# A change to a kernel

A Trainium2 kernel in raw Bass. Each change is traced through the code before it is run; then its result is given, and at the end why.

## The inputs

From the reference program:

~~~python
D_MODEL = 1024
BATCH = 1
SEQ = 512
DEPTH = 2
N_MIXERS = 2
HEAD_DIM_A = 64
DIL_GROUPS = ((128, 1), (512, 4), (2048, 16))
HEADS_PER_GROUP_A = 6
N_HEADS_A = HEADS_PER_GROUP_A * len(DIL_GROUPS)
WIDTH_A = N_HEADS_A * HEAD_DIM_A
N_BUCKETS = 32
T5_MAX_DISTANCE = 1024
N_HEADS_B = 16
QK_NOPE_DIM = 64
QK_ROPE_DIM = 32
V_HEAD_DIM = 64
Q_LORA_RANK = 256
KV_LORA_RANK = 128
WIDTH_B = N_HEADS_B * V_HEAD_DIM
IN_B = Q_LORA_RANK + KV_LORA_RANK + QK_ROPE_DIM + WIDTH_B
ROPE_THETA = 10000.0
Q_BLOCK = 128
DEPTH_A = (DEPTH + N_MIXERS - 1) // N_MIXERS
DEPTH_B = DEPTH // N_MIXERS
DEEPNORM_ALPHA = (2.0 * DEPTH) ** 0.25
DEEPNORM_BETA = (8.0 * DEPTH) ** -0.25
LN_EPS = 1e-5
RMS_EPS = 1e-6
NEG_INF = -1e30
N_META = 16
D_RNN = D_MODEL
LRU_HEADS = 16
LRU_HEAD_DIM = D_RNN // LRU_HEADS
CONV_A = 4
LRU_C = 8.0
D_CONV = D_MODEL
CONV_B = 3
N_GROUPS = 4
EXPERTS_PER_GROUP = 8
N_EXPERTS = N_GROUPS * EXPERTS_PER_GROUP
TOP_K = 2
D_EXPERT = D_MODEL // 2
BLK = 128
def setup_inputs(seed=0):
    out = dict(first_inputs(seed))
    for name, value in second_inputs(seed + 1).items():
        if name != "x":
            out[name + "_2"] = value
    return out
def setup_inputs(seed=0):
    import zlib
    import numpy as np
    out = dict(_drawn_inputs(seed))
    spreads = {}
    factors = {'c': 2.848,
     'rel_bias': 8.0,
     'ada_b': 8.0,
     'a_w_in': 4.845,
     'a_w_out': 6.33,
     'b_w_in': 2.958,
     'b_q_norm': 8.0,
     'b_w_uq': 8.0,
     'b_kv_norm': 8.0,
     'b_w_out': 2.967,
     'lru_conv_b_2': 3.353,
     'lru_b_a_2': 41.419,
     'lru_b_i_2': 21.352,
     'moe_b_group_2': 5.532,
     'moe_b_expert_2': 17.858}
    for name, (base, spread) in spreads.items():
        noise = np.random.default_rng([zlib.crc32(name.encode()), seed]).standard_normal(out[name].shape)
        drawn = base * np.exp(spread * noise) if base else spread * noise
        out[name] = __import__('jax').numpy.asarray(drawn.astype(out[name].dtype))
    for name, factor in factors.items():
        out[name] = (out[name] * factor).astype(out[name].dtype)
    return out
~~~

## The kernel

This version passes the check below. Parts that the changes do not touch are left out, as marked.

~~~python
from collections import deque
from contextlib import ExitStack
import numpy as np
import concourse.bass as bass
from concourse import mybir
F32 = mybir.dt.float32
BF16 = mybir.dt.bfloat16
I32 = mybir.dt.int32
U32 = mybir.dt.uint32
ALU = mybir.AluOpType
ACT = mybir.ActivationFunctionType
AX = mybir.AxisListType
P = 128
D = 1024
# ... lines 15 to 17 left out
META = 16
TM = META + S
# ... lines 20 to 33 left out
SCALE_B = float(QW) ** -0.5
# ... lines 35 to 48 left out
LN_EPS = 1e-5
# ... lines 50 to 65 left out
        step = dil // 4 if g == 2 else 1
# ... lines 67 to 107 left out
TURN = {k: n for n, k in enumerate(STREAM)}
# ... lines 109 to 150 left out
    after = [[order[i - 1]] if i else [] for i in range(len(order))]
# ... lines 152 to 154 left out
def with_router(out, l, order, hold=False):
# ... lines 156 to 207 left out
def build(nc, a, out):
    with ExitStack() as ctx:
        def sb(name, shape, dt=F32):
            return ctx.enter_context(nc.sbuf_tensor(name, shape, dt))
        def sem(name):
            return ctx.enter_context(nc.semaphore(name))
# ... lines 214 to 217 left out
        ident = sb("ident", [P, P])
        ones = sb("ones", [P, P])
        before = sb("before", [P, P], BF16)
# ... lines 221 to 227 left out
        spec = sb("spec", [P, 64])
        eps_col = spec[:, 63:64]
# ... lines 230 to 244 left out
        gates = arena[:, 25584:25594].rearrange("p (k t) -> p k t", k=2)
        ps = ctx.enter_context(nc.psum_tensor("ps", [P, 8, 512], F32))
        def at(o, n):
            return arena[:, o:o + n]
        X = at(0, 5 * D).rearrange("p (t d) -> p t d", d=D)
        HT = at(6144, DC * TM).rearrange("p (c t) -> p c t", t=TM)
        R0 = 10368
# ... lines 252 to 280 left out
        oT_b = HT[:, :, META:TM]
        yT = at(R0, DC * TM).rearrange("p (c t) -> p c t", t=TM)
        sT = at(R0 + 4224, 2 * TM).rearrange("p (c t) -> p c t", t=TM)
        fold_meta = at(R0 + 7920, META)
# ... lines 285 to 307 left out
        yin = [at(R0 + 2 * D * i, 2 * D).rearrange("p (k d) -> p k d", k=2) for i in range(5)]
# ... lines 309 to 335 left out
        block_hot = at(M0 + 1856, 10 * NBLK).rearrange("p (i b) -> p i b", b=NBLK)
        ovt = at(M0 + 5632, NOVER * NE)[0:1].rearrange("p (j e) -> p j e", e=NE)
        column_no = at(R0 + 14976, P)
        block_no = at(R0 + 15104, NBLK)
        assign_no = at(R0 + 15160, 10)
        part_no = at(R0 + 15170, 1)
        ovf = at(RT + 1250, NOVER + 1)
        prow = at(R0, P)
        prow2 = at(R0 + 128, P)
        brow = at(R0 + 256, 1536).rearrange("p (g i) -> p g i", g=3)
        bsel = at(R0 + 1792, 1536).rearrange("p (g i) -> p g i", g=3)
        relb = at(R0 + 3328, 18)
# ... lines 348 to 354 stand in the diff
        bvec = dram("bias_vectors", [HPG, 3, 512])
        x1_d = dram("x1_rows", [S, D])
        h_d = [dram(f"h_rows{l}", [(TM, S)[l], D]) for l in range(2)]
        ya_d = [dram(f"assignment_rows{l}", [2 * (TM, S)[l], D]) for l in range(2)]
        ya_half = [y.rearrange("r (h d) -> (r h) d", h=2) for y in ya_d]
        slab_landed = [sem(f"slab_landed{i}") for i in range(SLABS)]
        proj_done = sem("proj_done")
        proj_free = [sem(f"proj_free{i}") for i in range(2)]
        prow_set, prow_in, prow2_in = sem("prow_set"), sem("prow_in"), sem("prow2_in")
        first_act, first_vec = sem("first_act"), sem("first_vec")
        consts_in, numbers_set, hot_ready = sem("consts_in"), sem("numbers_set"), sem("hot_ready")
        rot_in = sem("rot_in")
# ... lines 367 to 388 left out
        route_ready = sem("route_ready")
        fac_in, fac_exp = sem("fac_in"), sem("fac_exp")
        s_ready, root_ready = sem("s_ready"), sem("root_ready")
        lam_a, lam_b = sem("lam_a"), sem("lam_b")
        rw_in, h_out = sem("rw_in"), sem("h_out")
        pg_in, pg_exp, onehot_ready, tok_ready = (sem(n) for n in ("pg_in", "pg_exp", "onehot_ready", "tok_ready"))
        order_ready, above_ready = sem("order_ready"), sem("above_ready")
        xe_landed = [sem(f"xe_landed{i}") for i in range(2)]
        xt_done, xet_copied, xet_half = sem("xt_done"), sem("xet_copied"), sem("xet_half")
        gu_ready, tanh_ready, hs_ready, tg_ready, hb_ready, y_ready, yo_ready = (
            sem(n) for n in ("gu_ready", "tanh_ready", "hs_ready", "tg_ready", "hb_ready", "y_ready", "yo_ready"))
        zg_ready, gate_done = sem("zg_ready"), sem("gate_done")
        yo_sent = [sem(f"yo_sent{i}") for i in range(2)]
        yin_in = [sem(f"yin_in{t}") for t in range(5)]
        alpha_done, scale_ready = sem("alpha_done"), sem("scale_ready")
        comb_done = sem("comb_done")
        gate_diags, summed_tile, bank_stats, row_scaled = (sem(n) for n in ("gate_diags", "summed_tile", "bank_stats", "row_scaled"))
        row_done = [sem(f"row_done{t}") for t in range(NT)]
        ov = [{n: sem(f"over_{n}{l}") for n in ("w", "x", "xt", "xc", "g", "t", "z", "hs", "tg", "h", "y", "yo", "out")}
              for l in range(2)]
        out_sent = sem("out_sent")
        weights_summed, tokens_summed = sem("weights_summed"), sem("tokens_summed")
        seven_done, first_kept, seven_read = sem("seven_done"), sem("first_kept"), sem("seven_read")
        rows_gated = sem("rows_gated")
        def slab(turn):
            s = SLOT[turn]
            return ring[:, s * SLAB:(s + 1) * SLAB] if s < RING else at((R0 + 8576, 8192, 4096)[s - RING], SLAB)
        def bank(name):
            return 2 * (JOB[name] % 2)
        def tokens(tile):
            return slice(0, META) if tile == 4 else slice(META + P * tile, META + P * (tile + 1))
        def rows_of(tile):
            return META if tile == 4 else P
        LN_TILES = [(l, t) for l, ts in ((0, range(4)), (1, range(4)), (2, ORDER_C), (3, (4, 0, 1, 2, 3)),
# ... lines 423 to 428 left out
        COMBINED = {k: i for i, k in enumerate(k for k in LN_TILES if k[0] in (3, 5))}
# ... lines 430 to 433 left out
        def first_bank(t, h):
            return ps[:, 4 + 2 * (t % 2) + (h if t < 2 else 0), :]
# ... lines 436 to 450 left out
        def turned_pair(n):
            return ps[:, 0:2, :].rearrange("p b (c t) -> p (b c) t", t=P)[:, :, 0:n]
        def turn_bank(n, h):
            return ps[:, 4 + 2 * (n % 2) + h, :]
# ... lines 455 to 536 left out
        def tail(t, i):
            c = tail_at(t) + i
            return spec[:, c:c + 1]
        def tail_rows(t):
            return ps[:, 2 * (t - 1):2 * t, :].rearrange("p b f -> p (b f)") if t in (1, 2) else X[:, t, :]
# ... lines 542 to 548 left out
        def token_parts():
            return [HT[:, 4 * h:4 * h + 4, META - 2 + SH * n:META - 2 + SH * (n + 1)] for h in range(2) for n in range(2)]
        def seven_bank(j, i):
            return ps[:, (SEVEN * j + i + 4) % 8, 0:SH]
# ... lines 553 to 555 left out
        def _(sp):
# ... lines 557 to 561 left out
            def experts(l):
                chosen, first = {}, TURN[("expert", l, (0, 0))]
                for _, _, (at_, w) in expert_stream(l):
# ... lines 565 to 573 left out
                    if turn == first + RING:
                        sp.wait_ge(*((yT_ready, DC) if l == 0 else (seven_done, SEVEN * len(SC_PAIRS))))
                    if turn == first + RING + 1:
                        done(sp, f"router{l}_3")
                    if turn == first + RING + 2:
# ... lines 579 to 581 left out
                if l == 0:
                    for turn in range(first + 3 * NE, first + 3 * NE + 2):
                        dense(turn)
                o, base = ov[l], first + RING - 1
# ... lines 586 to 603 left out
                for t in ((4, 0, 1, 2, 3), range(NT))[l]:
                    r = rows_of(t)
                    sp.dma_start(yin[t][0:r], ya_d[l][2 * P * t:2 * P * t + 2 * r, :].rearrange("(p k) d -> p k d", k=2))\
                      .then_inc(yin_in[t], 16)
# ... lines 608 to 615 left out
            for t in range(5):
                sp.wait_ge(yin_in[t], 16)
# ... lines 618 to 620 left out
            for t in (0, 1, 2, 3):
                for h in range(2):
                    sp.wait_ge(row_done[t], h + 1)
                    sp.dma_start(out[0, P * t:P * (t + 1), 512 * h:512 * h + 512], X[:, t, 512 * h:512 * h + 512]).then_inc(out_sent, 16)
            sp.wait_ge(out_sent, 128)
        @block.tensor
        def _(pe):
            count = [0]
            def begin(name, ahead=0):
# ... lines 630 to 633 left out
                return ps[:, 2 * (n % 2), :], ps[:, 2 * (n % 2) + 1, :]
# ... lines 635 to 641 left out
            def turn_tile(k, t):
                n = TURNED[(k, t)]
                r = rows_of(t)
                for h in range(2):
# ... lines 646 to 651 left out
                    for c in range(4):
                        f = P * (4 * h + c)
                        ins = pe.transpose(b[:, r * c:r * c + r], X[0:r, t, f:f + P], ident[0:r, 0:r])
                    ins.then_inc(turned, 1)
            def first_turn(t, h):
# ... lines 657 to 660 left out
                for c in range(4):
                    f = P * (4 * h + c)
                    ins = pe.transpose(first_bank(t, h)[:, P * c:P * (c + 1)], x_first[:, t, f:f + P], ident[:])
# ... lines 664 to 688 left out
            SPLIT = META + 3 * P
# ... lines 690 to 695 left out
            def start_early(jobs, k, t=2, lo=0, hi=SPLIT):
                for h in range(2):
                    pe.wait_ge(turn_copied[h], TURNED[(k, t)] + 1)
                for i, (name, turn, w, cols_, moving) in enumerate(jobs):
                    if lo == 0:
                        landed(pe, turn)
                        started[name] = begin(name, i)
                    chunk(started[name], w, cols_, moving, P, lo, hi)
# ... lines 704 to 707 left out
            WHOLE = (META, TM)
# ... lines 709 to 747 left out
            end(pe.transpose(b0[:, 0:NROWS], prow[0:NROWS, :], ident[0:NROWS, 0:NROWS]))
            def tables():
                pe.wait_ge(prow2_in, 16 * 5)
                b0, _ = begin("taps")
                end(pe.transpose(b0[:, 0:24 + LNROWS], prow2[0:24 + LNROWS, :], ident[0:24 + LNROWS, 0:24 + LNROWS]))
# ... lines 753 to 770 left out
            def mod_columns(i, b1):
                pe.wait_ge(mod_sum, i + 1)
                for m in range(4):
                    ins = pe.matmul(b1[:, 2 * m:2 * m + 2], mod_rows[i][:, P * m:P * (m + 1)], ident[:, 0:P:64], start=True, stop=True)
# ... lines 775 to 785 left out
            def first_queries():
# ... lines 787 to 790 left out
                for half in range(2):
                    pe.wait_ge(first_act, 2 * half + 2)
                    pe.wait_ge(first_vec, 2 * half + 2)
                    for c in range(2):
                        for k in range(4 * half, 4 * half + 4):
                            ins = pe.matmul(banks[c], w[:, k, P * c:P * (c + 1)], HT[:, k, META:TM], start=k == 0, stop=k == DC - 1)
                        if half:
                            end(ins)
            def qkv(g, i):
# ... lines 800 to 806 left out
                else:
                    n = i - 6
                    b0, _ = begin(f"qkv{g}_{i}")
                    lhs = [(HT[:, k, META + P * n:META + P * (n + 1)] if g == 0 else
                            HT[:, k, META + n:TM:4]) for k in range(DC)]
# ... lines 812 to 816 left out
            def rows_job(name):
# ... lines 818 to 820 left out
                for n in range(NT):
                    ins = pe.transpose(b0[0:HPG, P * n:P * (n + 1)], (negm if name[0] == "n" else den)[:, g, n, :], ident[:])
                end(ins)
            def scores_a(u):
# ... lines 825 to 831 left out
                for n in (n,) if g == 0 else range(NT):
# ... lines 833 to 835 left out
                    for i in range(2):
                        q, k = (x[g][64 * i:64 * i + 64, c, :] for x in (q_g, k_g))
                        ins = pe.matmul(ps[:, 4 + i, o:o + P * (k1 - k0)], q[:, t], k[:, P * k0:P * k1], start=True, stop=True)
# ... lines 839 to 843 left out
            def turn_probs(u, sp, width):
# ... lines 845 to 847 left out
                b = ps[:, (6, 1)[u % 2], :]
                for i in range(width // P):
                    ins = pe.transpose(b[:, P * i:P * (i + 1)], sp[u % 3][:, P * i:P * (i + 1)], ident[:])
                ins.then_inc(pt_ready, 1)
            def pv_a(u):
# ... lines 853 to 857 left out
                o = ps[:, (7, 3)[pair % 2], :]
# ... lines 859 to 863 left out
                for q, k, p, first, last in terms:
                    for i in range(2):
                        ins = pe.matmul(o[64 * i:64 * i + 64, q:q + P], v_g[g][:, k, HD * (h + i):HD * (h + i + 1)],
                                        pt_a[(u + i) % 4][:, p:p + P], start=first, stop=last)
# ... lines 868 to 915 left out
            for k in range(DC):
                i = ROPE * (k % 4)
                ins = pe.matmul(b0[i:i + ROPE, :], w[:, k, 3 * P:3 * P + ROPE], HT[:, k, META:TM], start=k < 4, stop=k >= 4)
# ... lines 919 to 969 left out
            def scores_b(u):
                h, t = unit_b(u)
                U = NUA + u
# ... lines 973 to 981 left out
                b = ps[:, 4 + U % 2, :]
                pe.matmul(b, qB[h % 4][0:QW, P * t:P * (t + 1)], kB[h % 4][0:QW, :], start=True, stop=True)\
                  .then_inc(scores_ready, 1)
            def pv_b(u, ks):
                h, t = unit_b(u)
                U = NUA + u
# ... lines 988 to 991 left out
                o = ps[:, (7, 3)[pair % 2], P * t:P * (t + 1)]
# ... lines 993 to 1053 left out
            def meta_out():
# ... lines 1055 to 1057 left out
                pe.matmul(b0[0:META, :], fold_meta, meta_parts[:, 0:512], start=True, stop=True).then_inc(half_out, 1)
                end(pe.matmul(b1[0:META, :], fold_meta, meta_parts[:, 512:D], start=True, stop=True))
# ... lines 1060 to 1087 left out
            def turn_rows(rows, n):
                for c in range(DC):
                    o = P * (c % 4)
                    ins = pe.transpose(ps[:, c // 4, o:o + n], rows[0:n, c:D:DC], ident[0:n, 0:n])
                return ins
            def wide(w, j, rows_t, bank_):
                for k in range(DC):
                    for i in range(2):
                        ins = pe.matmul(ps[CAP * i:CAP * (i + 1), bank_, 256 * j:256 * (j + 1)], rows_t[:, k, :],
                                        w[:, k, 256 * i:256 * (i + 1)], start=k == 0, stop=k == DC - 1)
                return ins
            def turn_hidden(src, bank_):
                for c in range(2):
                    ins = pe.transpose(ps[:, bank_, P * c:P * (c + 1)], src[:, c:256:2], ident[:])
                return ins
            def down(w, hidden, bank_):
                for k in range(FC):
                    for i in range(2):
                        o = D * (k % 2) + 512 * i
                        ins = pe.matmul(ps[CAP * i:CAP * (i + 1), bank_, :], hidden[:, k // 2, k % 2, :], w[:, k // 2, o:o + 512],
# ... lines 1108 to 1165 left out
            def experts(l):
                pe.wait_ge(proj_free[0], (count[0] + 1) // 2)
                pe.wait_ge(proj_free[1], count[0] // 2)
                turn_pair(l, 0)
                for n in range(NBS):
                    block_in(l, n)
                    if n == 0:
                        turn_pair(l, 1)
                    if n:
                        block_out(l, n - 1)
                    block_turn(l, n)
                    if n % 2 and n + 3 < NBS:
                        turn_pair(l, (n + 3) // 2)
# ... lines 1179 to 1195 stand in the diff
            for name, turn, w, cols_, moving in first:
                feature_major(name, w, cols_, moving)
            b11, b12, b21, b22 = token_parts()
            t1, t2, t3, t4 = token_sum
            def seven_products(j):
                turns, a11, a12, a21, a22, s1, s2, s4 = weight_parts(j)
                for t in turns:
                    landed(pe, t)
                for i, (w, m, summed) in enumerate(((a11, b11, 0), (a12, b21, 0), (s2, t2, 2), (s1, t1, 1), (s4, b22, 0),
                                                    (a21, t3, 3), (a22, t4, 4))):
                    if i == 0 and j >= 2:
                        pe.wait_ge(seven_read, 6 * (j - 1))
# ... lines 1208 to 1221 left out
                    product(seven_bank(j, i), [(w[:, k, :], m[:, k, :]) for k in range(4)]).then_inc(seven_done, 1)
            for j in range(len(SC_PAIRS)):
                seven_products(j)
            turns = [TURN[("sc_out", 0, s)] for s in range(2)]
            for t in turns:
                landed(pe, t)
            pe.wait_ge(first_kept, len(SC_PAIRS))
            pe.wait_ge(seven_read, 6 * len(SC_PAIRS))
            parts_d = [(shaped(turns[k // 4], 4, D), k % 4) for k in range(DC)]
            start_out("outD_0", 0, 0, lambda k: zT[:, k, 0:P], parts_d, rows_gated)
            pe.wait_ge(rows_gated, DC)
            out_and_turn(5, range(NT), lambda t, middle: token_major(f"outD_{t}", t, lambda k: zT[:, k, P * t:P * (t + 1)], parts_d, middle),
# ... lines 1234 to 1251 stand in the diff
        O_LAST = {}
        for u, (g, h, n) in enumerate(UNITS_A):
            O_LAST[3 * g + h // 2] = u
        for p_ in range(8):
            O_LAST[9 + p_] = NUA + 8 * p_ + 7
        O_AT = {u: p_ for p_, u in O_LAST.items()}
        def halves(ap2):
            return ap2.rearrange("p (a b) -> p a b", a=2)
        def job_bank(name, n=512):
            return ps[:, bank(name), 0:n]
        def job_pair(name, n=512):
            return ps[:, bank(name):bank(name) + 2, 0:n]
# ... lines 1264 to 1270 left out
        def _(act):
            own = [0]
            def mark(ins):
                own[0] += 1
                ins.then_inc(act_own, 1)
# ... lines 1276 to 1281 left out
            act.activation(csilu[:, 0, :], cols[:, PROWS["c"]:PROWS["c"] + DC], ACT.Tanh, scale=0.5).then_inc(lam_a, 1)
            act.wait_ge(lam_b, 1)
            mark(act.activation(lamc[:, 1, :], lamc[:, 0, :], ACT.Exp, scale=-1.0))
# ... lines 1285 to 1293 left out
            def turn_copy(k, t):
                n = TURNED[(k, t)]
                r = rows_of(t)
                for h in range(2 if turned_whole(k, t) else 1):
                    act.wait_ge(turned, 2 * n + 1 + h)
                    src = turn_bank(n, h)
                    for c in range(4):
                        scale, bias = turn_scales(k, t, 4 * h + c)
                        ins = act.activation(HT[:, 4 * h + c, tokens(t)], src[:, r * c:r * (c + 1)], ACT.Identity, bias=bias, scale=scale)
# ... lines 1303 to 1307 left out
                    if i > lag:
                        turn_copy(k, order[i - 1 - lag])
                    deviation(l, t)
                    if lag and i == 2:
                        turn_copy(k, order[1])
                        lag = 0
                turn_copy(k, order[-1])
            def combined_and_turned(k, l, order):
                for i, t in enumerate(order):
                    deviation(l, t)
                    if i:
                        turn_copy(k, order[i - 1])
# ... lines 1320 to 1326 stand in the diff
                settle()
                mark(act.activation(squared, x, ACT.Square, bias=tail(t, 1), accum_out=tail(t, 2)))
                settle()
                act.activation(tail(t, 3), tail(t, 2), ACT.Sqrt, bias=eps_col, scale=1.0 / D).then_inc(sd_ready, 1)
            def bank_root(t):
                act.wait_ge(bank_stats, (1, 2, 0, 3)[t])
                act.activation(tail(t, 3), tail(t, 2), ACT.Sqrt, bias=eps_col).then_inc(sd_ready, 1)
            def rescaled(t):
                act.wait_ge(scale_ready, 5 + t + 1)
                act.activation(X[:, t, :], tail_rows(t), ACT.Identity, scale=tail(t, 4), bias=tail(t, 5)).then_inc(normed, 2)
            def deviation(l, t):
                n = LN[(l, t)]
                act.wait_ge(var_ready, n + 1)
                r, o = rows_of(t), 32 * (n % 2)
                act.activation(spec[0:r, o + 15:o + 16], spec[0:r, o + 14:o + 15], ACT.Sqrt).then_inc(sd_ready, 1)
# ... lines 1342 to 1348 stand in the diff
                for c in range(4):
                    k = 4 * h + c
                    ins = act.activation(HT[:, k, tokens(t)], first_bank(t, h)[:, P * c:P * (c + 1)], ACT.Identity,
                                         bias=mod[:, 0, k:k + 1], scale=mod[:, 0, 8 + k:9 + k])
                    if c == 2:
                        ins.then_inc(turn_copied[h], 1)
                    elif c < 3:
                        mark(ins)
                ins.then_inc(first_act, 1)
            for h in range(2):
                taken(act, f"mod0_{h}")
                taken(act, f"mod0_{h + 2}")
# ... lines 1361 to 1375 left out
            def silu_tanh(name, dst, n=512):
                done(act, name)
                act.activation(dst, job_bank(name, n), ACT.Tanh, scale=0.5).then_inc(silu_ready, 1)
            def pt_copy(U, pT):
# ... lines 1380 to 1383 left out
                act.activation(pT[U % 4][:, 0:w], ps[:, (6, 1)[U % 2], 0:w], ACT.Copy).then_inc(pt_copied, 1)
# ... lines 1385 to 1458 left out
            for u in range(NUB + 2):
                if u < NUB:
                    U = NUA + u
                    act.wait_ge(max_ready, U + 1)
                    act.wait_ge(pt_ready, U - 2)
                    act.activation(scores_sb[U % 3], ps[:, 4 + U % 2, :], ACT.Exp, bias=nmax[:, 4 + U % 4:5 + U % 4],
                                   scale=SCALE_B, accum_out=dsum[:, U % 4:U % 4 + 1]).then_inc(scores_read, 1)
# ... lines 1466 to 1476 left out
            def lru_decay(c):
                if c >= 2:
                    act.wait_ge(yT_ready, c - 1)
                for name, dst, hbias in ((f"ra_{c}", sT, 0), (f"ri_{c}", gx, 1)):
                    done(act, name)
                    free(act.activation(halves(dst[:, c % 2, :]), job_pair(name, 264), ACT.Tanh, scale=0.5,
                                        bias=half_b[:, hbias, c:c + 1]), name)
                taken(act, f"ra_{c}")
                mark(act.activation(root[:, c % 2, :], sT[:, c % 2, :], ACT.Tanh, scale=lamc[:, 0, c:c + 1], bias=lamc[:, 0, c:c + 1]))
                settle()
                act.activation(sT[:, c % 2, :], sT[:, c % 2, :], ACT.Exp, scale=lamc[:, 1, c:c + 1], bias=lamc[:, 1, c:c + 1])\
                   .then_inc(s_ready, 1)
                act.activation(root[:, c % 2, :], root[:, c % 2, :], ACT.Sqrt, scale=-1.0).then_inc(root_ready, 1)
            for c in range(DC):
# ... lines 1491 to 1495 left out
                act.activation(tB, tB, ACT.Tanh, scale=GELU_C).then_inc(gelu_th, 1)
# ... lines 1497 to 1506 left out
            def xet_copy(l, j):
# ... lines 1508 to 1512 left out
                for c in range(last):
                    ins = act.activation(xeT[J % 2][:, c, 0:n], turned_pair(n)[:, c, :], ACT.Identity, scale=row_cols[:, l, 0, c:c + 1],
# ... lines 1515 to 1518 left out
            def gate_tanh(B):
# ... lines 1520 to 1522 left out
                act.activation(zg[B % 2], ps[:, 2 + B % 2, 0:256], ACT.Tanh, scale=0.5).then_inc(tanh_ready, 1)
            def yo_copy(B):
# ... lines 1525 to 1527 left out
                act.activation(yo[B % 2], ps[:, 6 + B % 2, :], ACT.Copy).then_inc(yo_ready, 1)
            def experts(l):
# ... lines 1530 to 1543 left out
                with act.If(n_over > 0):
                    for j in range(NOVER):
                        with act.If(n_over > j):
                            act.wait_ge(o["xt"], j + 1)
                            for c in range(DC):
                                act.activation(xeT[0][:, c, 0:CAP], turned_pair(CAP)[:, c, :], ACT.Identity,
                                               scale=row_cols[:, l, 0, c:c + 1], bias=row_cols[:, l, 1, c:c + 1]).then_inc(o["xc"], 1)
                            act.wait_ge(o["g"], j + 1)
                            act.activation(zg[0], ps[:, 2, 0:256], ACT.Tanh, scale=0.5).then_inc(o["t"], 1)
# ... lines 1553 to 1557 left out
                            act.activation(yo[0], ps[:, 6, :], ACT.Copy).then_inc(o["yo"], 1)
# ... lines 1559 to 1565 left out
                mark(act.activation(adr[:, 0:nt, 0:NG], adr[:, 0:nt, 0:NG], ACT.Exp))
                act.activation(sm[:, 5, 0:nt], sm[:, 4, 0:nt], ACT.Exp).then_inc(pg_exp, 1)
            route(0)
            experts(0)
            combined_and_turned(4, 3, (4, 0, 1, 2, 3))
            done(act, "cg_0")
            free(act.activation(halves(cgs[0]), job_pair("cg_0", SH), ACT.Copy), "cg_0")
            for j in range(len(SC_PAIRS)):
                act.wait_ge(seven_done, SEVEN * j + 1)
                if j >= 2:
                    act.wait_ge(seven_read, 6 * (j - 1))
                act.activation(part_sum[j % 2], seven_bank(j, 0), ACT.Copy).then_inc(first_kept, 1)
# ... lines 1578 to 1584 stand in the diff
            rescaled(0)
            bank_root(1)
            rescaled(1)
            sums(2)
            rescaled(2)
            bank_root(3)
            rescaled(3)
        @block.vector
        def _(vec):
            own = [0]
            def mark(ins):
                own[0] += 1
                ins.then_inc(vec_own, 1)
            def settle():
                vec.wait_ge(vec_own, own[0])
            def step(ins):
                mark(ins)
                settle()
# ... lines 1603 to 1635 left out
            def turn_copy(k, t):
# ... lines 1637 to 1642 left out
                for c in range(4):
                    scale, bias = turn_scales(k, t, 4 + c)
                    ins = vec.tensor_scalar(HT[:, 4 + c, tokens(t)], src[:, r * c:r * (c + 1)], scale, bias, ALU.mult, ALU.add)
# ... lines 1646 to 1710 left out
            def gate_diagonals(l):
                for c in range(DC):
                    ins = vec.tensor_scalar(gate_b[:, P * c:P * (c + 1)], ident[:], mod[:, l, 16 + c:17 + c], None, ALU.mult)
# ... lines 1714 to 1722 left out
            def mod_columns(i):
# ... lines 1724 to 1727 left out
                step(vec.tensor_reduce(m, ps[:, bank(name) + 1, 0:8].rearrange("p (m j) -> p m j", j=2), AX.X, ALU.add))
# ... lines 1729 to 1758 left out
            def scores_max_a(u):
# ... lines 1760 to 1765 left out
                b, sp = ps[:, 4 + u % 2, :], scores_sb[u % 3]
                if g == 0:
# ... lines 1768 to 1773 left out
                    vec.tensor_reduce(negm[:, 0, n, h:h + 1], sp[:, 0:w], AX.X, ALU.max, negate=True).then_inc(max_ready, 1)
                else:
# ... lines 1776 to 1778 left out
                    vec.tensor_reduce(negm[:, g, :, h], tiles4(sp), AX.X, ALU.max, negate=True).then_inc(max_ready, 1)
            def o_copy_a(pair):
                vec.wait_ge(pv_done, O_LAST[pair] + 1)
                g = pair // 3
                src, dst = ps[:, (7, 3)[pair % 2], :], oT_a[:, pair, :]
# ... lines 1784 to 1842 left out
            step(vec.tensor_tensor(s_, d_[:, 0, :], d_[:, 1, :], ALU.add))
            step(vec.tensor_tensor(s_, s_, d_[:, 2, :], ALU.add))
            step(vec.reciprocal(s_, s_))
            vec.tensor_tensor(m_, m_, spread(s_, 1, 3), ALU.mult).then_inc(factors_ready, 1)
            for c in (7, 8):
                silu_times(f"sgA_{c}", sg_a[:, c, :], c)
            settle()
            for c in range(9):
                if c == 3:
                    gate_o((6, 7, 8))
                    settle()
                done(vec, f"fac_{c}")
# ... lines 1855 to 1861 stand in the diff
                settle()
                step(vec.bn_aggr(spec[0:r, o + 12:o + 14], spec[0:r, o:o + 12]))
                vec.tensor_scalar(spec[0:r, o + 14:o + 15], spec[0:r, o + 13:o + 14], LN_EPS, None, ALU.add).then_inc(var_ready, 1)
            def statistics(l, t):
                for h in range(2):
                    half_statistics(l, t, h)
                variance(l, t)
            def inverse_deviation(l, t):
                n = LN[(l, t)]
                r, o = rows_of(t), 32 * (n % 2)
                vec.wait_ge(sd_ready, n + 1)
                step(vec.reciprocal(spec[0:r, o + 16:o + 17], spec[0:r, o + 15:o + 16]))
                return X[0:r, t, :], spec[0:r, o + 12:o + 13], spec[0:r, o + 16:o + 17], spec[0:r, o + 17:o + 18]
# ... lines 1875 to 1879 left out
            def half_of(name, h):
# ... lines 1881 to 1884 left out
                return ps[:, bank(name) + h, :]
            def gated_residual(l, t, name, h):
# ... lines 1887 to 1893 left out
                step(vec.scalar_tensor_tensor(X[:, t, s], X[:, t, s], ALPHA, ztmp[:, s], ALU.mult, ALU.add))
                half_statistics(l, t, h)
            def residual(l, t, name, h):
# ... lines 1897 to 1899 left out
                ins = vec.scalar_tensor_tensor(X[0:r, t, s], X[0:r, t, s], ALPHA, half_of(name, h)[0:r], ALU.mult, ALU.add)
# ... lines 1901 to 1913 left out
            vec.tensor_reduce(fold4, ident[:].rearrange("p (g m) -> p m g", m=ROPE), AX.X, ALU.add).then_inc(fold4_set, 1)
# ... lines 1915 to 1948 left out
            def scores_max_b(U):
                vec.wait_ge(scores_ready, U + 1)
                step(vec.tensor_reduce(nmax[:, U % 4:U % 4 + 1], ps[:, 4 + U % 2, :], AX.X, ALU.max, negate=True))
# ... lines 1952 to 1956 left out
            def o_copy_b(pair):
                vec.wait_ge(pv_done, O_LAST[pair] + 1)
                vec.scalar_tensor_tensor(oT_b[:, pair - 9, :], ps[:, (7, 3)[pair % 2], :], 0.5, sgB[:, pair - 9, :],
# ... lines 1960 to 1980 left out
            vec.tensor_reduce(fold_meta, ident[:].rearrange("p (g m) -> p m g", m=32)[:, 0:META, :], AX.X, ALU.add).then_inc(fold_meta_set, 1)
# ... lines 1982 to 2013 left out
            def route(l):
# ... lines 2015 to 2027 left out
                mark(vec.tensor_tensor(key_col[0:NE], key[0:NE], ident[0:NE, 0:NE], ALU.mult))
                mark(vec.tensor_scalar(need_i, need_i, 6, None, ALU.arith_shift_right))
                settle()
                mark(vec.tensor_reduce(cnt[0:NE, 1, 0:1], key_col[0:NE], AX.X, ALU.add))
# ... lines 2032 to 2044 left out
                mark(vec.tensor_reduce(cnt[0:NE, 0, 0:1], key[0:NE], AX.X, ALU.add))
# ... lines 2046 to 2059 left out
                step(vec.tensor_reduce(slot_of[:, 0:nt, :].rearrange("p t k -> p k t"), picked[:, :, 0:nt, :], AX.X, ALU.add))
# ... lines 2061 to 2071 left out
                step(vec.tensor_reduce(sm[:, 6, 0:nt], adr[:, 0:nt, 0:NG], AX.X, ALU.add))
                step(vec.scalar_tensor_tensor(sm[:, 7, 0:nt], sm[:, 5, 0:nt], 1.0, sm[:, 6, 0:nt], ALU.add, ALU.mult))
                step(vec.reciprocal(gates[:, 0, 0:nt], sm[:, 7, 0:nt]))
                mark(vec.tensor_tensor(gates[:, 1, 0:nt], gates[:, 0, 0:nt], sm[:, 5, 0:nt], ALU.mult))
# ... lines 2076 to 2087 left out
                step(vec.tensor_reduce(ovf[0:1, 0:NOVER], ovt, AX.X, ALU.add))
                step(vec.tensor_scalar(ovf[0:1, 0:NOVER], ovf[0:1, 0:NOVER], float(NE - 1), None, ALU.min))
                vec.tensor_copy(over_i[0:1, :], ovf[0:1, :]).then_inc(route_ready, 1)
            def turned_hidden(bank_):
                return ps[:, bank_, 0:256].rearrange("p (c h t) -> p h c t", c=2, h=2)
            def hidden(B):
                vec.wait_ge(tanh_ready, B + 1)
                z, b = zg[B % 2], 2 + B % 2
                vec.scalar_tensor_tensor(z, z, 1.0, ps[:, b, 0:256], ALU.add, ALU.mult).then_inc(zg_ready, 1)
# ... lines 2097 to 2099 left out
                vec.scalar_tensor_tensor(hs[B % 2], z, 0.5, ps[:, b, 256:512], ALU.mult, ALU.mult).then_inc(hs_ready, 1)
# ... lines 2101 to 2105 left out
            def experts(l):
# ... lines 2107 to 2119 left out
                with vec.If(n_over > 0):
                    for j in range(NOVER):
                        with vec.If(n_over > j):
                            vec.wait_ge(o["t"], j + 1)
                            vec.scalar_tensor_tensor(zg[0], zg[0], 1.0, ps[:, 2, 0:256], ALU.add, ALU.mult).then_inc(o["z"], 1)
                            vec.wait_ge(o["z"], j + 1)
                            vec.scalar_tensor_tensor(hs[0], zg[0], 0.5, ps[:, 2, 256:512], ALU.mult, ALU.mult).then_inc(o["hs"], 1)
# ... lines 2127 to 2132 left out
            def alpha(l, t):
                r, x = rows_of(t), X[0:rows_of(t), t, :]
                vec.wait_ge(h_out, 16 * (5 if l == 0 else 9))
                vec.wait_ge(lnp_in, 32 * (3 + 2 * l))
                step(vec.scalar_tensor_tensor(x, x, ALPHA, lnp[0:r, 0, :], ALU.mult, ALU.mult))
                vec.scalar_tensor_tensor(x, lnp[0:r, 1, :], ALPHA, x, ALU.mult, ALU.add).then_inc(alpha_done, 1)
            def first_rows(l):
                vec.wait_ge(xt_done, NPR * l + 1)
                for c in range(DC // 2, DC):
                    ins = vec.tensor_scalar(xeT[NPR * l % 2][:, c, :], turned_pair(P)[:, c, :], row_cols[:, l, 0, c:c + 1],
                                            row_cols[:, l, 1, c:c + 1], ALU.mult, ALU.add)
                    if c < DC - 1:
                        mark(ins)
                ins.then_inc(xet_half, 1)
            def combine(l, t, between=None):
                n = COMBINED[(3 + 2 * l, t)]
                r = rows_of(t)
                x, y = X[0:r, t, :], yin[t][0:r]
                vec.wait_ge(alpha_done, 5 if l == 0 else 9)
                vec.wait_ge(yin_in[t], 16 * (l + 1))
                mark(vec.scalar_tensor_tensor(x, y[:, 0, :], gates[0:r, 0, t:t + 1], x, ALU.mult, ALU.add))
                if between:
                    between()
                settle()
                ins = vec.scalar_tensor_tensor(x, y[:, 1, :], gates[0:r, 1, t:t + 1], x, ALU.mult, ALU.add)
                if l == 0:
                    ins.then_inc(comb_done, 1)
                    vec.wait_ge(comb_done, n + 1)
                    statistics(3, t)
                else:
                    step(ins)
# ... lines 2164 to 2177 stand in the diff
                    mark(vec.bn_stats(parts[:, 6 * h:6 * h + 6], x[:, 512 * h:512 * h + 512]))
                settle()
                vec.bn_aggr(spec[:, tail_at(t) + 1:tail_at(t) + 3], parts).then_inc(bank_stats, 1)
            def tail_scale(t):
                vec.wait_ge(sd_ready, LN[(5, 0)] + t + 1)
                step(vec.reciprocal(tail(t, 4), tail(t, 3)))
                if t == 2:
                    vec.tensor_tensor(tail(t, 5), tail(t, 1), tail(t, 4), ALU.mult).then_inc(scale_ready, 1)
                else:
                    vec.scalar_tensor_tensor(tail(t, 5), tail(t, 1), -1.0, tail(t, 4), ALU.mult, ALU.mult).then_inc(scale_ready, 1)
            def tail_affine(t, first=0):
                for h in range(2):
                    s = slice(512 * h, 512 * h + 512)
                    if first == 0:
                        vec.wait_ge(normed, 2 * LN[(5, t)] + 2)
                        step(vec.tensor_tensor(X[:, t, s], X[:, t, s], lnp[:, 0, s], ALU.mult))
                    else:
                        vec.wait_ge(row_scaled, h + 1)
                    vec.tensor_tensor(X[:, t, s], X[:, t, s], lnp[:, 1, s], ALU.add).then_inc(row_done[t], 1)
# ... lines 2197 to 2215 left out
            def seven_sums(j, first, second):
                u, v = part_sum[j % 2], part_sum[2]
                (c11, c12), (c21, c22) = ((x[:, 0:SH], x[:, SH:NC_]) for x in (first, second))
# ... lines 2219 to 2231 left out
                step(vec.tensor_scalar(y, z[:, 0:S], tap(0), None, ALU.mult))
                for k in (1, 2):
                    step(vec.scalar_tensor_tensor(y, z[:, k:S + k], tap(k), y, ALU.mult, ALU.add))
            def row_affine(t, i):
                x = X[:, t, :]
                if i == 0:
                    vec.wait_ge(lnp_in, 32 * 4)
                    vec.wait_ge(normed, 2 * LN[(3, t)] + 2)
                    vec.wait_ge(turned, 2 * TURNED[(4, t)] + 2)
                    step(vec.tensor_tensor(x, x, lnp[:, 0, :], ALU.mult))
                else:
                    vec.tensor_tensor(x, x, lnp[:, 1, :], ALU.add).then_inc(ln_done, 1)
# ... lines 2244 to 2253 stand in the diff
            taken(vec, "cg_0")
            done(vec, "cv_0")
            free(vec.tensor_tensor(halves(zpad[0]), halves(cgs[0]), job_pair("cv_0", SH), ALU.mult), "cv_0")
            taken(vec, "cv_0")
            convolved(0)
            for j, (kind, c) in enumerate(SC_PAIRS):
                if j + 1 < len(SC_PAIRS):
                    weights_sum(j + 1)
                if kind == "conv":
                    seven_sums(j, cgs[c % 2], zpad[c % 2])
                    step(vec.tensor_tensor(zpad[c % 2], cgs[c % 2], zpad[c % 2], ALU.mult))
                    convolved(c)
                else:
                    seven_sums(j, cgs[0], cgs[1])
                    for i in range(2):
                        y = zT[:, c + i, :]
                        vec.tensor_tensor(y, y, cgs[i][:, 2:NC_], ALU.mult).then_inc(rows_gated, 1)
                    vec.wait_ge(rows_gated, c + 2)
                if 1 <= j <= 2 * NT:
                    row_affine((j - 1) // 2, (j - 1) % 2)
            clear_routing()
# ... lines 2275 to 2281 stand in the diff
            tile_statistics(1)
            tail_scale(1)
            combine(1, 3)
            tile_statistics(3)
            vec.wait_ge(lnp_in, 32 * 6)
            tail_scale(2)
            tail_scale(3)
            tail_affine(1, first=1)
            tail_affine(2)
            tail_affine(3)
        @block.gpsimd
        def _(pool):
            own = [0]
            def mark(ins):
                own[0] += 1
                ins.then_inc(pool_own, 1)
            def settle():
                pool.wait_ge(pool_own, own[0])
            mark(pool.memset(ident[:], 0.0))
# ... lines 2301 to 2303 left out
            pool.affine_select(out=ident[:], in_=ident[:], compare_op=ALU.not_equal, fill=1.0, base=0,
# ... lines 2305 to 2336 left out
            def affine(l, t):
                n = LN[(l, t)]
                r = rows_of(t)
                x = X[0:r, t, :]
# ... lines 2341 to 2349 left out
            pool.dma_start(X[:, 0:NT, :], a["x"][0].rearrange("(t p) d -> p t d", p=P)).then_inc(x_back, 16)
            pool.wait_ge(factors_ready, 1)
            pool.wait_ge(lnp_in, 32)
            for t in range(NT):
                affine(0, t)
                pool.dma_start(x1_d[P * t:P * (t + 1), :], X[:, t, :]).then_inc(x1_out, 16)
# ... lines 2356 to 2366 left out
            pool.dma_start(X[:, 0:NT, :], x1_d.rearrange("(t p) d -> p t d", p=P)).then_inc(x1_back, 16)
            pool.dma_start(meta_x[0:META, :], a["meta_tokens_2"]).then_inc(meta_in, 16)
# ... lines 2369 to 2390 left out
            for at_, pattern, first in ((block_no[:, 0:FIXED], [[1, FIXED]], NBS - FIXED),
# ... lines 2392 to 2395 left out
                pool.iota(at_, pattern=pattern, base=first, channel_multiplier=0, allow_small_or_imprecise_dtypes=True)\
# ... lines 2397 to 2410 left out
            def rows_out(l, t):
                r0 = P * t
                pool.wait_ge(normed, 2 * LN[(2 + 2 * l, t)] + 2)
                pool.dma_start(h_d[l][r0:r0 + rows_of(t), :], X[0:rows_of(t), t, :]).then_inc(h_out, 16)
# ... lines 2415 to 2431 left out
            def experts(l):
# ... lines 2433 to 2439 left out
                for n in range(NBS):
# ... lines 2441 to 2443 left out
                    if l == 0 and n == LENT_BACK:
                        pool.wait_ge(*consumed(max(t for t in range(len(STREAM)) if SLOT[t] == LENT and STREAM[t][1] == 0)))
                        pool.dma_start(X[0:META, 4, :], h_d[0][S:TM, :]).then_inc(meta_back, 16)
                    if l == 1 and n == NBS - 2:
                        pool.wait_ge(alpha_done, 9)
# ... lines 2449 to 2465 left out
            def combined(l, order):
                for t in order:
                    pool.wait_ge(yin_in[t], 16 * (l + 1))
                if l == 0:
                    pool.wait_ge(alpha_done, 5)
# ... lines 2471 to 2482 left out
            for t in range(2):
                pool.wait_ge(normed, 2 * LN[(5, t)] + 2)
                for h in range(2):
                    x, s = X[:, t, :], slice(512 * h, 512 * h + 512)
# ... lines 2487 to 2515 left out
~~~

## The check

Each version is built for the chip and then run in the instruction-level simulator with its race detector on. The run must end, and the outputs must be finite and agree with the reference within bounds. A version can fail by a data race, a semaphore race, a deadlock, NaN or inf, wrong values, a read of memory that it has not written, or a refusal by the build. The simulator fills memory that was never written with NaN and refuses most reads of bytes that still belong to an earlier tile.

## Change 1, to the kernel above

~~~diff
--- before.py
+++ after.py
@@ -348,7 +348,7 @@
         hsel = lnp[0:HPG, 0, 0:GC * P].rearrange("p (c f) -> p c f", f=P)
         meta_x = X[:, 4, :]
         squared = at(6144, D)
-        gate_diag = at(R0 + 8576, 4 * P).rearrange("p (t k f) -> p t k f", t=2, k=2)
+        gate_diag = [at(o, 4 * P).rearrange("p (t k f) -> p t k f", t=2, k=2) for o in (R0 + 10448, R0 + 8576)]
         mod_rows = [at(512 * i, 512) for i in range(4)]
         def dram(name, shape, dt=F32):
             return nc.dram_tensor(name, shape, dt, kind="Internal").ap()
@@ -1179,17 +1179,32 @@
                 block_out(l, NBS - 1)
                 pe.wait_ge(yo_ready, NBS * (l + 1))
                 over_blocks(l)
+            def rows_kept(l):
+                pe.wait_ge(alpha_done, (5, 9)[l])
+                for t in (1, 2):
+                    for h in range(2):
+                        pe.matmul(ps[:, 2 * (t - 1) + h, :], ident[:], X[:, t, 512 * h:512 * h + 512], start=True, stop=False)
+                pe.wait_ge(gate_diags, 4 * (l + 1))
+            def rows_summed(l, t):
+                pe.wait_ge(yin_in[t], 16 * (l + 1))
+                for h in range(2):
+                    for k in range(2):
+                        ins = pe.matmul(ps[:, 2 * (t - 1) + h, :], gate_diag[l][:, t - 1, k, :], yin[t][:, k, 512 * h:512 * h + 512],
+                                        start=False, stop=k == 1)
+                ins.then_inc(summed_tile, 1)
             route(0)
             experts(0)
             HALVES = ((META - 2, META - 2 + 257), (META - 2 + 257, TM))
             first = [(f"{n}_0", t, shaped(t, DC, 512), slice(0, P), HALVES)
                      for n, t in (("cg", TURN[("sc_in", 0, (1, 0))]), ("cv", TURN[("sc_in", 0, (2, 0))]))]
+            rows_kept(0)
+            rows_summed(0, 1)
             turn_tile(4, 4)
+            rows_summed(0, 2)
             turn_tile(4, 0)
             turn_tile(4, 1)
-            start_early(first, 4, 0, 0, META + P)
             turn_tile(4, 2)
-            start_early(first, 4, 1, META + P, HALVES[1][0])
+            start_early(first, 4, 1, 0, HALVES[1][0])
             turn_tile(4, 3)
             start_early(first, 4, 2, HALVES[1][0], SPLIT)
             ht_wait(pe, 4)
@@ -1234,18 +1249,9 @@
                          router(1))
             route(1)
             experts(1)
-            pe.wait_ge(alpha_done, 9)
+            rows_kept(1)
             for t in (1, 2):
-                for h in range(2):
-                    pe.matmul(ps[:, 2 * (t - 1) + h, :], ident[:], X[:, t, 512 * h:512 * h + 512], start=True, stop=False)
-            pe.wait_ge(gate_diags, 4)
-            for t in (1, 2):
-                pe.wait_ge(yin_in[t], 32)
-                for h in range(2):
-                    for k in range(2):
-                        ins = pe.matmul(ps[:, 2 * (t - 1) + h, :], gate_diag[:, t - 1, k, :], yin[t][:, k, 512 * h:512 * h + 512],
-                                        start=False, stop=k == 1)
-                ins.then_inc(summed_tile, 1)
+                rows_summed(1, t)
             assert count[0] == len(JOBS)
         GELU_C = float(np.sqrt(2.0 / np.pi))
         ztmp = at(R0 + 13056, D)
@@ -1320,7 +1326,7 @@
                 turn_copy(k, order[-1])
             def sums(t):
                 x = tail_rows(t)
-                act.wait_ge(summed_tile, t)
+                act.wait_ge(summed_tile, 2 + t)
                 mark(act.activation(squared, x, ACT.Copy, accum_out=tail(t, 0)))
                 settle()
                 mark(act.activation(tail(t, 1), tail(t, 0), ACT.Copy, scale=-1.0 / D))
@@ -1342,7 +1348,7 @@
                 if l == 3:
                     m = COMBINED[(l, t)]
                     act.wait_ge(scale_ready, m + 1)
-                    act.activation(X[0:r, t, :], X[0:r, t, :], ACT.Identity, scale=spec[0:r, o + 16:o + 17],
+                    act.activation(X[0:r, t, :], tail_rows(t)[0:r], ACT.Identity, scale=spec[0:r, o + 16:o + 17],
                                    bias=spec[0:r, o + 17:o + 18]).then_inc(normed, 2)
             def first_turn_copy(t, h):
                 act.wait_ge(turned, FIRST_TURNS.index((t, h)) + 1)
@@ -1578,7 +1584,7 @@
             normed_and_turned(5, 4, range(NT))
             route(1)
             experts(1)
-            act.wait_ge(gate_diags, 4)
+            act.wait_ge(gate_diags, 8)
             mark(act.activation(tail(2, 3), eps_col, ACT.Sqrt))
             settle()
             bank_root(0)
@@ -1855,7 +1861,8 @@
                 free(vec.tensor_tensor(oT_a[:, c, :], oT_a[:, c, :], job_bank(f"fac_{c}"), ALU.mult), f"fac_{c}")
             def half_statistics(l, t, h):
                 o, r = 32 * (LN[(l, t)] % 2), rows_of(t)
-                mark(vec.bn_stats(spec[0:r, o + 6 * h:o + 6 * h + 6], X[0:r, t, 512 * h:512 * h + 512]))
+                x = tail_rows(t) if l == 3 else X[:, t, :]
+                mark(vec.bn_stats(spec[0:r, o + 6 * h:o + 6 * h + 6], x[0:r, 512 * h:512 * h + 512]))
             def variance(l, t):
                 n = LN[(l, t)]
                 r, o = rows_of(t), 32 * (n % 2)
@@ -2164,14 +2171,15 @@
             def scaled(t):
                 _, mean, inv, shift = inverse_deviation(3, t)
                 vec.scalar_tensor_tensor(shift, mean, -1.0, inv, ALU.mult, ALU.mult).then_inc(scale_ready, 1)
-            def gates_spread():
-                step(vec.memset(eps_col, LN_EPS))
+            def gates_spread(l):
+                if l:
+                    step(vec.memset(eps_col, LN_EPS))
                 for t in (1, 2):
                     for k in range(2):
-                        vec.tensor_scalar(gate_diag[:, t - 1, k, :], ident[:], gates[:, k, t:t + 1], None, ALU.mult).then_inc(gate_diags, 1)
+                        vec.tensor_scalar(gate_diag[l][:, t - 1, k, :], ident[:], gates[:, k, t:t + 1], None, ALU.mult).then_inc(gate_diags, 1)
             def tile_statistics(t):
                 if t == 1:
-                    vec.wait_ge(summed_tile, 1)
+                    vec.wait_ge(summed_tile, 3)
                 x = tail_rows(t)
                 parts = spec[:, 32:44]
                 for h in range(2):
@@ -2244,10 +2252,16 @@
             route(0)
             experts(0)
             vec.wait_ge(y_ready, NBS)
+            gates_spread(0)
             weights_sum(0)
             order = (4, 0, 1, 2, 3)
             for i, t in enumerate(order):
-                combine(0, t, (lambda: scaled(order[i - 1])) if i else None)
+                if t in (1, 2):
+                    vec.wait_ge(summed_tile, t)
+                    statistics(3, t)
+                    scaled(order[i - 1])
+                else:
+                    combine(0, t, (lambda: scaled(order[i - 1])) if i else None)
             scaled(3)
             turn_copy(4, 3)
             tokens_sum()
@@ -2275,7 +2289,7 @@
             finish_and_turn(5, range(NT), lambda t, h: residual(4, t, f"outD_{t}", h), logits(1), choose(1, range(NT)))
             route(1)
             experts(1)
-            gates_spread()
+            gates_spread(1)
             combine(1, 0)
             tile_statistics(0)
             tail_scale(0)
~~~

### Trace

1. Hunks in order.
- `gate_diag` becomes a list: [0] at R0+10448, [1] at R0+8576, 512 columns each.
- PE: new `rows_kept(l)` and `rows_summed(l, t)`, on banks 2(t-1)+h, with `alpha_done`, `gate_diags`, `yin_in` and `summed_tile`. They are called for layer 0 around `turn_tile(4, 4)`. The first `start_early` merges into the one after `turn_tile(4, 2)`.
- PE end: the layer 1 code is replaced by the same helpers.
- ACT `sums`: the wait becomes 2+t.
- ACT `deviation`: for l == 3 the source is `tail_rows(t)[0:r]`.
- ACT tail: `gate_diags` 4 becomes 8.
- DVE `half_statistics`: l == 3 reads `tail_rows(t)`.
- DVE `gates_spread(l)`: memset only for l = 1. `tile_statistics` waits 3.
- DVE layer 0 loop: tiles 1 and 2 skip `combine` and do wait, `statistics`, `scaled`. `gates_spread(0)` is added before `weights_sum(0)`, and the tail calls `gates_spread(1)`.

2. `gate_diag[0]` space. `yin` covers R0 to R0+10240, so R0+10448..10960 lies above it. R0+8576 would have fallen inside `yin[4]` (R0+8192..10240), which layer 0 uses, so the two addresses differ for a reason. A slab slot starts at R0+8576, and the other tenants of R0+10448 stand in left-out lines. Whether `xeT`, the weight sums or that slab share these bytes at this moment cannot be settled from the print. This stays open.

3. `gate_diags` counts. Each `gates_spread` makes 2 x 2 = 4 increments: 4 after layer 0, 8 after layer 1. PE waits 4*(l+1), giving 4 and 8. ACT waits 8 before reading `eps_col`, and the layer 1 memset precedes those last four through `step`. The counts agree. The gates used as pointer scalars are produced in `route(0)`, with all of `experts(0)` between.

4. `summed_tile` counts. Each `rows_summed` adds 1: layer 0 gives 1 and 2, layer 1 gives 3 and 4. DVE waits t, i.e. 1 and 2, in layer 0. `tile_statistics(1)` waits 3 and `sums(2)` waits 4. All match.

5. PSUM accumulation. `rows_kept(0)` writes banks 0 to 3 whole, all 512 columns and 128 partitions, with start=True and stop=False. `rows_summed` adds with start=False. For tile 1 the banks are 0 and 1, for tile 2 they are 2 and 3. Do the transposes placed between clear the bits? `turn_tile` writes `turn_bank`, banks 4 to 7. By the Trainium skill's PSUM page the clearing is confined to the bank written, so the partial sums in 2 and 3 survive `turn_tile(4, 4)`.

6. Old users of banks 0 to 3. Expert blocks put transposes in 0 and 1 and gate/up results in 2 and 3. PE has passed the last block's hidden values and `yo_ready` NBS*(l+1), which descend from those reads. `rows_kept` also waits `alpha_done` 5, the same figure `combine` uses for layer 0. No bank overlap appears there.

7. New users of banks 0 to 3. `first` holds `cg_0` and `cv_0`, whose `begin` hands out pairs 0/1 and 2/3. Previously their first chunk was issued after `turn_tile(4, 1)`, when tile 2 would still sit in banks 2 and 3. Now both begin after `turn_tile(4, 2)`. That transposes X tile 2, which ACT writes from banks 2 and 3 in `deviation(3, 2)` with `normed`; the wait inside `turn_tile` is left out, but its input is exactly that output. DVE's `bn_stats` precedes through `var_ready`. The merged chunk spans 0 to META-2+257 = 271, and tile 1 ends at 272, so waiting for the copy of tile 1 suffices.

8. `scaled` and the `spec` halves. Trip i=2, t=1: `statistics(3, 1)`, then `scaled(0)`. Trip i=3, t=2: `statistics(3, 2)`, then `scaled(1)`. Trip i=4, t=3: `combine(0, 3, ...)` with `scaled(2)` between. Adjacent tiles use different 32-column halves, and `scaled` waits `sd_ready`, so ACT has read column o+14 before the half is reused. `scale_ready` still grows by one per tile, matching ACT's m+1. Operands are legal: `bn_stats` and ACTIVATE each take one PSUM input and write SBUF.

9. The removed `combine` calls carried increments. For l == 0 `combine` does `ins.then_inc(comb_done, 1)` then `vec.wait_ge(comb_done, n + 1)`, with `n = COMBINED[(3 + 2 * l, t)]`. `COMBINED` enumerates the `LN_TILES` keys of 3 and 5, and the entry for 3 is `(3, (4, 0, 1, 2, 3))`. So tile 4 has n=0, tile 0 has n=1, tile 1 has n=2, tile 2 has n=3, tile 3 has n=4. Does anything now stand in for tiles 1 and 2?

10. By hand:
- tile 4: `comb_done` 1, wait 1, passes.
- tile 0: 2, wait 2, passes.
- tile 1: the new branch waits `summed_tile` 1, with no `comb_done` increment.
- tile 2: the same, `summed_tile` 2, still 2.
- tile 3: the second multiply-add raises it to 3, and the wait asks for 5.

The diff adds no `comb_done` increment on PE or elsewhere, and the `COMBINED` dictionary is unchanged.

11. Could a left-out line increment `comb_done`? The printed increment already yields exactly n+1 at every old trip, so an additional source would have let the old wait be met before its own write landed. That would have exposed `statistics` to stale rows in the version that passes. The Pool `combined` shows waits only on `yin_in` and `alpha_done` in its printed part. A second source is thus very unlikely.

12. Consequences. DVE stops inside `combine(0, 3)`, after `scaled(2)`. `statistics(3, 3)` is never issued, `var_ready` for tile 3 never comes, and ACT stops in `deviation(3, 3)`. `turn_tile(4, 3)` needs tile 3 normalised, so PE stops too, and SP ends in waits for `row_done`.

13. Weighing. The shortfall 3 against 5 holds on every schedule. The open question about R0+10448 is only possible, with nothing printed that shows a clash. PSUM order and the other counts hold. The forecast is a hang at `vec.wait_ge(comb_done, 5)` in the layer 0 combination of tile 3.

Verdict before the run: it deadlocks (chance of passing: 4 in 100).

### Result

The version deadlocked.

~~~text
DeadlockException: Deadlock detected!
simulate(): machine quiescent with 20 timeline(s) still parked — deadlock:
  core 0 I-1122: parked on SemWait { wait: SyncWait { sync_type: semaphore, id: 252, ant_name: Some("seven_done"), wait_mode: sem_ge_imm, wait_value: Some(28), wait_reg: None }, receive_overhead_ns: 0 }
  core 0 I-14405: parked on SemWait { wait: SyncWait { sync_type: semaphore, id: 155, ant_name: Some("var_ready"), wait_mode: sem_ge_imm, wait_value: Some(18), wait_reg: None }, receive_overhead_ns: 8 }
  core 0 I-17776: parked on SemWait { wait: SyncWait { sync_type: semaphore, id: 214, ant_name: Some("comb_done"), wait_mode: sem_ge_imm, wait_value: Some(5), wait_reg: None }, receive_overhead_ns: 7 }
  core 0 I-19866: parked on SemWait { wait: SyncWait { sync_type: semaphore, id: 158, ant_name: Some("ln_done"), wait_mode: sem_ge_imm, wait_value: Some(12), wait_reg: None }, receive_overhead_ns: 8 }
[cut]
~~~

## Trying a fix

Steps 9 and 10 found it: the vector engine parks on `comb_done` 5 with three increments made. `var_ready` 18 is tile 3's statistics, behind that wait. The second `bn_stats` of tiles 1 and 2 can supply both increments in order, keeping every printed threshold and the total five.

~~~diff
--- before.py
+++ after.py
@@ -1863,5 +1863,10 @@
                 o, r = 32 * (LN[(l, t)] % 2), rows_of(t)
                 x = tail_rows(t) if l == 3 else X[:, t, :]
-                mark(vec.bn_stats(spec[0:r, o + 6 * h:o + 6 * h + 6], x[0:r, 512 * h:512 * h + 512]))
+                ins = vec.bn_stats(spec[0:r, o + 6 * h:o + 6 * h + 6], x[0:r, 512 * h:512 * h + 512])
+                if l == 3 and t in (1, 2) and h == 1:
+                    ins.then_inc(comb_done, 1)
+                    vec.wait_ge(comb_done, COMBINED[(l, t)] + 1)
+                else:
+                    mark(ins)
             def variance(l, t):
                 n = LN[(l, t)]
~~~

The count now reaches 3 and 4 after tiles 1 and 2, so tile 3 raises it to 5. Each increment follows the preceding wait, and `variance` still settles the first half before `bn_aggr`. The second half is covered by the new wait. The main remaining risk is another tenant of `R0 + 10448`, or a left-out wait or bank hand-over that the deadlock concealed. Chance of passing: 66 in 100.

The patched version passed the check.

The pass confirms that the two missing `comb_done` increments were the deadlock, and that no second fault behind it shows in the simulator; the patched version was not run on a chip. It cures the fault. The new wait stands where the own-semaphore wait covered the second `bn_stats`, so no order beyond need is added, and no part of the change is given up. The printed layer 1 path needs no such repair, since it does not use `comb_done`.

## Why change 1 failed

The rule, from the code, is that a wait's value must not exceed the total count that the semaphore can reach without that wait having passed, the increments already made included. Before the change `combine(0, t)` ran for all five tiles, so calls and `COMBINED` indices agreed. A chip would hang too: the Trainium skill's page "Debugging Trainium Hangs" names unsatisfiable semaphore waits as a cause.

The trace in hindsight. Steps 9 and 10 decided it, and the run bears them out.

Step 12 is false in "SP ends in waits for `row_done`": SP must first pass `seven_done, SEVEN * len(SC_PAIRS)` in `experts(1)`, which cannot be met here. The parked `seven_done` 28 is likely not that wait. Each pair makes seven products, so 28 is four pairs, while `row_affine` runs up to j = 2 * NT = 8 and so needs at least nine pairs. It is likely a still earlier wait of SP, for ring space, in a left-out line.

Step 2 rested on left-out lines about R0+10448, and step 7 on a left-out wait in `turn_tile`. The patched version keeps both arrangements and passes, which settles them for the simulator's run only. Step 11 reasoned about unseen increments; the parked wait agrees with it.

To carry over. When some trips of a loop stop making an increment, count the total that each remaining wait can still see and compare it with the value it asks for. This matters most where that value comes from an index table that the change leaves as it was.
